# A change to a kernel

A Trainium2 kernel in raw Bass. Each change is traced through the code before it is run; then its result is given, and at the end why.

## The inputs

From the reference program:

~~~python
D_MODEL = 1024
BATCH = 1
SEQ = 256
DEPTH = 2
GRID_W = 64
CTX_LEN = 256
EPS = 1e-6
HEAD_DIM = 64
ATT_HEADS = D_MODEL // 128
ATT_KV_HEADS = ATT_HEADS // 4
ATT_GROUP = ATT_HEADS // ATT_KV_HEADS
WINDOW = 128
BLOCK = 128
ROPE_THETA = 10000.0
ATT_W = ATT_HEADS * HEAD_DIM
KV_W = ATT_KV_HEADS * HEAD_DIM
GLA_HEADS = D_MODEL // 256
GLA_DK = 64
GLA_DV = 64
GLA_LOWRANK = 16
GLA_TAU = 16.0
GLA_CHUNK = 64
GLA_KW = GLA_HEADS * GLA_DK
GLA_VW = GLA_HEADS * GLA_DV
CONV_CH = D_MODEL // 4
CONV_K = 3
MIX_W = ATT_W + GLA_VW + CONV_CH
IN_SIZES = (ATT_W, KV_W, KV_W, GLA_KW, GLA_KW, GLA_VW, GLA_VW, GLA_VW, GLA_LOWRANK, GLA_LOWRANK, CONV_CH, CONV_CH, CONV_CH)
IN_W = ATT_W + 2 * KV_W + 2 * GLA_KW + 3 * GLA_VW + 2 * GLA_LOWRANK + 3 * CONV_CH
D_FF = ((8 * D_MODEL // 3 + 127) // 128) * 128
N_EXPERTS = 8
TOP_K = 2
D_FF_EXPERT = D_FF // 2
N_DENSE = (DEPTH + 1) // 2
N_MOE = DEPTH // 2
kernel_name = 'hybrid_parallel_heads_dit_block'
F32 = jnp.float32
def setup_inputs(seed: int = 0) -> dict:
    key = jax.random.key(seed)
    ks = jax.random.split(key, 24)
    D = D_MODEL
    nrm = lambda k, shape, s: jax.random.normal(k, shape, F32) * s
    return {
        'x': nrm(ks[0], (BATCH, SEQ, D), 1.0),
        'c': nrm(ks[1], (BATCH, D), 1.0),
        'ctx': nrm(ks[2], (BATCH, CTX_LEN, D), 1.0),
        'c_ctx': nrm(ks[3], (D,), 1.0),
        'w_mod': nrm(ks[4], (DEPTH, D, 6 * D), 0.5 * D ** -0.5),
        'b_mod': nrm(ks[5], (DEPTH, 6 * D), 0.02),
        'norm1_g': 1.0 + nrm(ks[6], (DEPTH, D), 0.05),
        'norm2_g': 1.0 + nrm(ks[7], (DEPTH, D), 0.05),
        'w_in': nrm(ks[8], (DEPTH, D, IN_W), D ** -0.5),
        'w_out': nrm(ks[9], (DEPTH, MIX_W, D), MIX_W ** -0.5),
        'attn_sink': nrm(ks[10], (DEPTH, ATT_HEADS), 0.5),
        'gla_w2_f': nrm(ks[11], (DEPTH, GLA_LOWRANK, GLA_KW), GLA_LOWRANK ** -0.5),
        'gla_b_f': nrm(ks[12], (DEPTH, GLA_KW), 0.5),
        'gla_w2_b': nrm(ks[13], (DEPTH, GLA_LOWRANK, GLA_KW), GLA_LOWRANK ** -0.5),
        'gla_b_b': nrm(ks[14], (DEPTH, GLA_KW), 0.5),
        'gla_norm_g': 1.0 + nrm(ks[15], (DEPTH, GLA_DV), 0.05),
        'conv_w': nrm(ks[16], (DEPTH, CONV_K, CONV_CH), CONV_K ** -0.5),
        'ffn_w_gu': nrm(ks[17], (N_DENSE, D, 2 * D_FF), D ** -0.5),
        'ffn_w_down': nrm(ks[18], (N_DENSE, D_FF, D), D_FF ** -0.5),
        'router_w': nrm(ks[19], (N_MOE, D, N_EXPERTS), D ** -0.5),
        'expert_w_gu': nrm(ks[20], (N_MOE, N_EXPERTS, D, 2 * D_FF_EXPERT), D ** -0.5),
        'expert_w_down': nrm(ks[21], (N_MOE, N_EXPERTS, D_FF_EXPERT, D), D_FF_EXPERT ** -0.5),
        'final_norm_g': 1.0 + nrm(ks[22], (D,), 0.05),
    }
def setup_inputs(seed=0):
    import zlib
    import numpy as np
    out = dict(_drawn_inputs(seed))
    spreads = {}
    factors = {'attn_sink': 27.296, 'gla_norm_g': 3.801}
    for name, (base, spread) in spreads.items():
        noise = np.random.default_rng([zlib.crc32(name.encode()), seed]).standard_normal(out[name].shape)
        drawn = base * np.exp(spread * noise) if base else spread * noise
        out[name] = __import__('jax').numpy.asarray(drawn.astype(out[name].dtype))
    for name, factor in factors.items():
        out[name] = (out[name] * factor).astype(out[name].dtype)
    return out
~~~

## The kernel

This version passes the check below. Parts that the changes do not touch are left out, as marked.

~~~python
from contextlib import ExitStack
import numpy as np
import concourse.bass as bass
from concourse import mybir
F32 = mybir.dt.float32
F32R = mybir.dt.float32r
I32 = mybir.dt.int32
U32 = mybir.dt.uint32
ALU = mybir.AluOpType
ACT = mybir.ActivationFunctionType
AX = mybir.AxisListType
P = 128
D = 1024
KT = D // P
CTX, LAT = 256, 256
T = CTX + LAT
NTT = T // P
EPS = 1e-6
LAYERS = 2
HEADS, HD = 8, 64
AT = HEADS * HD // P
CH = 64
NCH = T // CH
GT = 2
TAU = 16.0
FM = 16
FJ = 11
NE = 8
# ... lines 29 to 32 left out
H = 3
PROJ, OUT, BLOCK = FM + 8, KT, 2 * FJ + KT
M0 = 16
SQ0 = 4
LA, LK, LQ, AK, SB, SC, SX, AQ = 0, 1, 3, 5, 6, 8, 10, 12
def build(nc, d, out):
    ctx = ExitStack()
    with ctx:
# ... lines 41 to 53 left out
        reset = sb("reset", [P, T])
# ... lines 55 to 64 left out
        w2 = sb("w2", [CH, LAYERS, GT * P])
        gla_b = sb("gla_b", [P, LAYERS, 2, GT])
# ... lines 67 to 82 left out
        decay = sb("decay", [P, 2, GT * NCH])
        gss = sb("gss", [P, NTT * 8])
# ... lines 85 to 89 left out
        pick = sb("pick", [P, 2, 2, NE])
        region = ExitStack()
        hhi = sb("hhi", [P, KT, T], F32R, region)
# ... lines 93 to 99 stand in the diff
        gb, gkp, gk = sq, xn, hf
        region = ExitStack()
        fhi = sb("fhi", [P, FJ, T], F32R, region)
# ... lines 103 to 119 left out
        before = sb("before", [P, P], F32, region)
# ... lines 121 to 129 left out
        la = sb("la", [CH, T], F32, region)
        lk = sb("lk", [P, GT, T], F32, region)
        lq = sb("lq", [P, GT, T], F32, region)
# ... lines 133 to 137 left out
        vt = sb("vt", [P, NTT, 384], F32, region)
        gate = sb("gate", [P, NTT, 512], F32, region)
        part = ExitStack()
        state = sb("state", [P, 2, NCH + 1, GT * CH], F32, part)
        am = sb("am", [P, 2, 4 * P], F32, part)
        go = sb("go", [P, NTT, 512], F32, part)
        part.close()
        asc = sb("asc", [P, 3072], F32, region)
        akz = sb("akz", [P, 2, T], F32, region)
        region.close()
# ... lines 148 to 153 stand in the diff
        rt2 = asc[:, 1024:2048]
        ps = ctx.enter_context(nc.psum_tensor("ps", [P, 8, 512], F32))
        def sem(name):
            return ctx.enter_context(nc.semaphore(name))
        def sems(name, n):
            return [sem(f"{name}{i}") for i in range(n)]
        landed = sems("landed", R)
# ... lines 161 to 167 stand in the diff
        c_done = sem("c_done")
        c_hi = sem("c_hi")
        const_in = sem("const_in")
# ... lines 171 to 189 stand in the diff
        abs_done = sems("abs_done", LAYERS)
        sp_ready = sems("sp_ready", LAYERS)
        d_ready = sems("d_ready", LAYERS)
        e_ready = sems("e_ready", LAYERS)
        e_used = sems("e_used", LAYERS)
        kt_done = sems("kt_done", LAYERS)
        kt_out = sems("kt_out", LAYERS)
        dec_ready = sems("dec_ready", LAYERS)
# ... lines 198 to 202 left out
        o_out = sems("o_out", LAYERS)
# ... lines 204 to 214 left out
        pT_out = sems("pT_out", LAYERS)
        pv_done = sems("pv_done", LAYERS)
        esk_ready = sems("esk_ready", LAYERS)
# ... lines 218 to 234 stand in the diff
        tope_ready = sem("tope_ready")
        lgT_done = sem("lgT_done")
        lgT_out = sem("lgT_out")
# ... lines 238 to 261 left out
        def proj_units(l):
            fm = [("fm", l, m) for m in range(FM)]
            return (fm[:5] + [("tv", l, i) for i in range(4)] + fm[5:10] + [("tg", l, i) for i in range(4)]
                    + fm[10:])
        START = mods(0, 0, M0)
# ... lines 267 to 275 left out
        PROJ_STAGE = [proj0, proj_units(1)]
# ... lines 277 to 279 left out
        V_PROJ = [len(START), len(stream0) + 2 * BLOCK]
# ... lines 281 to 361 left out
        def split_hi(act, v, cols, i=None):
            slot = v % R
            if i is None:
                act.wait_ge(landed[slot], 16 * (v // R + 1))
                if v >= H:
                    act.wait_ge(split_used, v - H + 1)
            else:
                act.wait_ge(landed[slot], i * (16 * BLOCK // R) + 16 * (v // R + 1))
                act.wait_ge(split_used, i * BLOCK + (v - H + 1))
            nc.scalar.activation(whi[:, v % H, 0:cols], raw[:, slot, 0:cols], ACT.Copy).then_inc(hi_ready, 1)
        def split_lo(dve, v, cols, i=None):
            dve.wait_ge(hi_ready, v + 1 if i is None else i * BLOCK + (v + 1))
            nc.vector.tensor_tensor(wlo[:, v % H, 0:cols], raw[:, v % R, 0:cols],
                                    whi[:, v % H, 0:cols].bitcast(F32), ALU.subtract).then_inc(lo_ready, 1)
        def x_ready(eng, n, k):
            if n == 0:
                if k == 0:
                    eng.wait_ge(x_in, 16)
            elif n in (1, 3):
                eng.wait_ge(x_mixed[n // 2], k + 1)
            elif n == 2:
                eng.wait_ge(down_out[0], 1 + KT + k + 1)
            else:
                eng.wait_ge(x_last, k + 1)
# ... lines 386 to 391 stand in the diff
            return CTX if l else 0
        def att_tiles(l):
# ... lines 394 to 398 left out
        def gla_reads(l):
            return range(2 if l else 0, NTT)
        @block.tensor
        def _(pe):
            def mod_unit(v):
# ... lines 404 to 413 left out
                for kk in range(2):
                    k = 2 * (q % 4) + kk
                    for w in (whi, wlo):
                        mm = nc.tensor.matmul(ps[0:4, 7, :], c_split[:, k, :], w[:, v % H, kk * 512:(kk + 1) * 512],
                                              start=(k == 0 and w is whi), stop=(k == KT - 1 and w is wlo))
                mm.then_inc(split_used, 1)
            turned = [0]
            def mod_turns(n):
                for g in range(turned[0], n):
# ... lines 423 to 427 left out
                    for m in range(4):
                        mm = nc.tensor.transpose(ps[:, MOD_BANK(g), 4 * m:4 * m + 4],
                                                 modrow[0:4, g % 2, m * P:(m + 1) * P], ident[0:4, 0:4])
                    mm.then_inc(modT_done, 1)
# ... lines 432 to 436 left out
            def fm_tile(v, outp, xh, xl, nk, norm=None):
                s = v % H
                for k in range(nk):
                    if norm is not None:
                        pe.wait_ge(hlo_done, KT * norm + k + 1)
                    mm = three(outp, whi[:, s, k * P:(k + 1) * P], wlo[:, s, k * P:(k + 1) * P],
# ... lines 443 to 448 left out
            def projection(l):
                def fm(v, f):
                    c0 = q_col(l) if f not in (LA, LK, LK + 1, AK) else 0
                    pe.wait_ge(lo_ready, v + 1)
                    if SX <= f - 2 < AQ:
                        pe.wait_ge(cx_out[l], f - 2 - SX + 1)
                    elif f >= 2:
                        pe.wait_ge(fm_out[l], f - 1 - (AQ - SX if f - 2 >= AQ else 0))
                    fm_tile(v, ps[:, f % 2, c0:T], lambda k: hhi[:, k, c0:T], lambda k: hlo[:, k, c0:T],
                            KT, norm=2 * l if f == LA else None).then_inc(split_used, 1)
                def tm(v, i, n, t0):
                    pe.wait_ge(lo_ready, v + 1)
                    s = v % H
                    for kk in range(2):
                        k = 2 * i + kk
                        for t in range(t0, NTT):
# ... lines 465 to 469 left out
                            mm = nc.tensor.matmul(o, hl, wh, start=False, stop=(k == KT - 1))
                    mm.then_inc(split_used, 1)
                for n, (kind, _l, m) in enumerate(PROJ_STAGE[l]):
# ... lines 473 to 478 stand in the diff
                        if m == 0:
                            pe.wait_ge(v_out[l], NTT)
# ... lines 481 to 483 left out
            def gla(l):
                reads = list(gla_reads(l))
                n_u = n_at = n_o = 0
# ... lines 487 to 509 stand in the diff
                    if dr == 0:
                        pe.wait_ge(zeroed[l], 1)
# ... lines 512 to 517 stand in the diff
                            for h in range(4):
                                p, hh = h // 2, h % 2
                                mm = nc.tensor.matmul(
                                    ps[CH * hh:CH * hh + CH, (6, 4)[n_u % 2], (2 * c + p) * CH:(2 * c + p + 1) * CH],
                                    gkt[:, t, c, h * CH:(h + 1) * CH], vt[:, t, P + h * CH:P + (h + 1) * CH],
                                    start=True, stop=True)
                        mm.then_inc(u_done[l], 1)
# ... lines 525 to 530 stand in the diff
                            mm = nc.tensor.matmul(ps[:, n_at % 2, 2 * p * P:2 * (p + 1) * P],
                                                  gkp[:, p, t * P:(t + 1) * P], gqp[:, :, p, t * P:(t + 1) * P],
                                                  start=True, stop=True)
# ... lines 534 to 542 stand in the diff
                        bank = 2 + n_o % 2
                        for h in range(4):
                            pv0 = P + h // 2 * P
# ... lines 546 to 548 left out
                        for ci, c in enumerate(gla_chunks(dr)):
                            for h in range(4):
                                p, hh = h // 2, h % 2
                                o0 = h * P + hh * CH
                                mm = nc.tensor.matmul(
# ... lines 554 to 557 left out
                        mm.then_inc(o_done[l], 1)
# ... lines 559 to 562 left out
                pe.wait_ge(st_ready[l], 4 * NTT)
                for f in range(GT):
                    for n, t in enumerate(reads):
                        mm = nc.tensor.transpose(ps[:, 4 + f, t * P:(t + 1) * P],
                                                 gb[:, n // 2, (n % 2) * 256 + f * P:(n % 2) * 256 + (f + 1) * P],
                                                 ident[:, :])
                    mm.then_inc(yT_done[l], 1)
            def attention(l):
                tiles = att_tiles(l)
                for j in range(AT + 1):
                    src = aq[:, j, CTX:T] if j < AT else ak[:, CTX:T]
                    mm = nc.tensor.matmul(ps[:, j // 2, (j % 2) * LAT:(j % 2) * LAT + LAT], rot[:, :], src,
                                          start=True, stop=True)
                mm.then_inc(rot_done[l], 1)
# ... lines 577 to 579 left out
                pe.wait_ge(mixlo[l], GT)
# ... lines 581 to 780 left out
        def _(act):
            done = [0]
            def then(ins):
                done[0] += 1
                ins.then_inc(act_order, 1)
                act.wait_ge(act_order, done[0])
            act.dma_start(c_raw[:, :], d["c"]).then_inc(c_in, 16)
            act.dma_start(xT[:, :, :], d["x"]).then_inc(x_in, 16)
            for name, dst in CONSTS(locals_=dict(
# ... lines 790 to 792 left out
                act.dma_start(dst[:], d[name]).then_inc(const_in, 16)
            def hi(v):
                split_hi(act, v, cols_of(v))
            def mod_rows(v):
                _kind, l, q = unit_of(v)
                if q % 4 == 3:
                    g = l * MODT // 4 + q // 4
                    act.wait_ge(split_used, v + 1)
# ... lines 801 to 809 left out
            def norm_scale(n):
# ... lines 811 to 813 left out
                nc.scalar.activation(rs[:, c0:T], rs[:, c0:T], ACT.Exp, scale=-0.5).then_inc(rs_ready, 1)
# ... lines 815 to 819 left out
            def projection(l):
                c0 = q_col(l)
                for n, (kind, _l, f) in enumerate(PROJ_STAGE[l]):
                    v = V_PROJ[l] + n
                    if kind == "fm" and not SX <= f < AQ:
                        act.wait_ge(split_used, v + 1)
                        src = ps[:, f % 2, :]
                        if f == LA:
                            dst, src = la[:, :], src[0:CH, :]
                        elif f < LQ:
                            dst = lk[:, f - LK, :]
                        elif f < AK:
                            dst, src = lq[:, f - LQ, c0:T], src[:, c0:T]
                        elif f == AK:
                            dst = ak[:, :]
                        elif f < SC:
                            dst, src = s_b[:, f - SB, c0:T], src[:, c0:T]
                        elif f < SX:
                            dst, src = s_c[:, f - SC, c0:T], src[:, c0:T]
                        else:
                            dst, src = aq[:, f - AQ, c0:T], src[:, c0:T]
                        nc.scalar.activation(dst, src, ACT.Copy).then_inc(fm_out[l], 1)
                    if kind == "tg" and f == 3:
                        act.wait_ge(split_used, v + 1)
                        for t in gla_reads(l):
                            nc.scalar.activation(gate[:, t, :], ps[:, 2 + t, :], ACT.Silu).then_inc(g_out[l], 1)
# ... lines 846 to 881 stand in the diff
                            act.wait_ge(u_done[l], NTT)
# ... lines 883 to 891 stand in the diff
                                v = V_GLA0 + 2 * (NTT * dr + step) + n
                                mod_rows(v)
                                hi(v + H)
                        if t in reads:
                            act.wait_ge(o_done[l], n_o + 1)
                            nc.scalar.activation(
                                go[:, t, 256 * dr:256 * dr + 256].rearrange("p (g b n) -> p g b n", b=2, n=CH),
# ... lines 899 to 904 stand in the diff
                nc.scalar.activation(gss[:, 0:n8], gss[:, 0:n8], ACT.Exp, scale=-0.5).then_inc(grs_ready[l], 1)
                c0 = q_col(l)
                act.wait_ge(yT_done[l], GT)
                for f in range(GT):
                    nc.scalar.activation(hhi[:, AT + f, c0:T], ps[:, 4 + f, c0:T], ACT.Copy,
                                         scale=gla_g[:, l:l + 1]).then_inc(mixhi[l], 1)
                act.wait_ge(conv_out[l], 2)
                for f in range(2):
                    nc.scalar.activation(hhi[:, AT + GT + f, c0:T], s_b[:, f, c0:T], ACT.Copy
                                         ).then_inc(mixhi[l], 1)
            def attention(l):
# ... lines 916 to 925 left out
                for i in range(n_items + 4):
                    if i >= 11 and i % 8 == 3:
                        tail((i - 11) // 8)
                    if i < n_items:
# ... lines 930 to 932 left out
                        nc.scalar.activation(prob[:, i % 3, 0:keys(i) * P], ps[:, i % 2, 0:keys(i) * P], ACT.Exp,
                                             bias=negm[:, i:i + 1], scale=HD ** -0.5,
                                             accum_out=psumrow[:, i:i + 1]).then_inc(p_ready[l], 1)
                        h = i % HEADS
                        nc.scalar.activation(esink[:, i:i + 1], sink[:, l, h:h + 1], ACT.Exp,
                                             bias=negm[:, i:i + 1]).then_inc(esk_ready[l], 1)
# ... lines 939 to 1038 left out
            for dst, name in ((slots, "slots"), (before, "before")):
                act.dma_start(dst[:], d[name]).then_inc(moe_const, 16)
# ... lines 1041 to 1048 left out
            nc.scalar.activation(gate2[:, :, 1:2], gate2[:, :, 0:1], ACT.Exp).then_inc(tope_ready, 1)
# ... lines 1050 to 1054 left out
        def _(pool):
            def norm_lo(n):
                c0 = first_col(n)
                for k in range(KT):
                    pool.wait_ge(hhi_done, KT * n + k + 1)
                    nc.gpsimd.tensor_tensor(hlo[:, k, c0:T], hf[:, k % 2, c0:T], hhi[:, k, c0:T].bitcast(F32),
                                            ALU.subtract).then_inc(hlo_done, 1)
            def ffn(l, blocks):
                c0 = q_col(l)
                with pool.Fori(0, blocks) as i:
                    for j in range(FJ):
                        pool.wait_ge(fhi_ready[l], i * FJ + (j + 1))
# ... lines 1067 to 1073 stand in the diff
                        ins = nc.gpsimd.memset(buf, 0.0)
                ins.then_inc(zeroed[l], 1)
                pool.wait_ge(y_ready[l], 1)
                for n in range(2):
                    ins = nc.gpsimd.memset(akz[CH * (1 - n):CH * (2 - n), n, :], 0.0)
                ins.then_inc(zeroed[l], 1)
# ... lines 1080 to 1087 left out
        def _(dve):
            V = nc.vector
            done = [0]
            def then(ins):
                done[0] += 1
                ins.then_inc(dve_order, 1)
                dve.wait_ge(dve_order, done[0])
# ... lines 1095 to 1097 left out
            def mods_in(n):
                for g in range(taken[0], n):
# ... lines 1100 to 1104 left out
                    V.tensor_tensor(mod[:, l, 8 * m:8 * m + 8], modsum[:, g % 2, :], b_mod[:, l, 8 * m:8 * m + 8],
                                    ALU.add).then_inc(mod_out, 1)
# ... lines 1107 to 1117 left out
            def norm_apply(n):
# ... lines 1119 to 1121 left out
                for k in range(KT):
# ... lines 1123 to 1125 left out
                    for kind, a, b in kinds_of(c0):
                        sh = 2 * (3 * KT * which + k) + kind
                        ins = V.tensor_scalar(hf[:, k % 2, a:b], xn[:, k % 2, a:b],
                                              gain[:, l, which, 2 * k + kind:2 * k + kind + 1],
                                              mod[:, l, sh:sh + 1], ALU.mult, ALU.add)
                        if kind == 1:
                            ins.then_inc(hf_ready, 1)
            def projection(l):
                c0 = q_col(l)
                for n, (kind, _l, f) in enumerate(PROJ_STAGE[l]):
                    v = V_PROJ[l] + n
                    if kind == "tv" and f == 3:
                        dve.wait_ge(split_used, v + 1)
                        for t in range(NTT):
                            V.tensor_copy(vt[:, t, :], ps[:, 2 + t, 0:384]).then_inc(v_out[l], 1)
                    if kind == "fm" and SX <= f < AQ:
                        g = f - SX
                        dve.wait_ge(split_used, v + 1)
# ... lines 1144 to 1147 left out
                        V.tensor_tensor(cx[:, g, s0:2, 1:LAT + 1],
                                        ps[:, f % 2, c0:T].rearrange("p (s n) -> p s n", n=LAT),
                                        s_c[:, g, c0:T].rearrange("p (s n) -> p s n", n=LAT),
                                        ALU.mult).then_inc(cx_out[l], 1)
# ... lines 1152 to 1159 stand in the diff
                dve.wait_ge(cx_out[l], g + 1)
                y = s_c[:, g, c0:T].rearrange("p (s n) -> p s n", n=LAT)
                then(V.tensor_scalar(y, cx[:, g, s0:2, 1:LAT + 1], conv_w[:, l, 1, g:g + 1], None, ALU.mult))
                then(V.scalar_tensor_tensor(y, cx[:, g, s0:2, 0:LAT], conv_w[:, l, 0, g:g + 1], y,
                                            ALU.mult, ALU.add))
                then(V.scalar_tensor_tensor(y, cx[:, g, s0:2, 2:LAT + 2], conv_w[:, l, 2, g:g + 1], y,
                                            ALU.mult, ALU.add))
                V.tensor_tensor(s_b[:, g, c0:T], s_c[:, g, c0:T], s_b[:, g, c0:T], ALU.mult
                                ).then_inc(conv_out[l], 1)
            def gla(l):
# ... lines 1170 to 1221 stand in the diff
                        if t in reads:
                            dve.wait_ge(at_done[l], n_at + 1)
                            if n_at:
                                dve.wait_ge(o_done[l], n_at)
                            V.copy_predicated(am[:, dr, :].rearrange("p (h n) -> p h n", n=P),
                                              gmask[:, dr:dr + 1, :].broadcast_to([P, 4, P]),
                                              ps[:, n_at % 2, :].rearrange("p (h n) -> p h n", n=P)
                                              ).then_inc(am_ready[l], 1)
                            n_at += 1
                        dve.wait_ge(u_done[l], n_u + 1)
                        for ci, c in enumerate(gla_chunks(dr)):
                            for p in range(GT):
                                col = p * NCH + 2 * t + c
                                ins = V.scalar_tensor_tensor(
                                    state[:, dr, 2 * step + ci + 1, p * CH:(p + 1) * CH],
                                    state[:, dr, 2 * step + ci, p * CH:(p + 1) * CH],
                                    decay[:, dr, col:col + 1],
                                    ps[:, (6, 4)[n_u % 2], (2 * c + p) * CH:(2 * c + p + 1) * CH],
                                    ALU.mult, ALU.add)
                            ins.then_inc(st_ready[l], 1)
                            dve.wait_ge(st_ready[l], 2 * n_u + ci + 1)
                        if l == 0:
                            for n in range(2):
# ... lines 1245 to 1250 stand in the diff
                sqv = gtt[:, :, :, :].rearrange("p a g t -> p (a g t)")[:, 0:512 * n]
                dve.wait_ge(o_out[l], 2 * n)
                then(V.tensor_tensor(sqv.rearrange("p (t n) -> p t n", t=n), o4, o4, ALU.mult))
                V.tensor_reduce(gss[:, 0:8 * n], sqv.rearrange("p (h n) -> p h n", n=CH), AX.X, ALU.add
                                ).then_inc(ss_ready[l], 1)
                then(V.tensor_tensor(o4, o4, gate[:, t0:NTT, :], ALU.mult))
                dve.wait_ge(grs_ready[l], 1)
                oh = o4.rearrange("p t (h n) -> p (t h) n", n=CH)
# ... lines 1259 to 1261 left out
                V.tensor_tensor(yv, o4[:, :, 0:256], o4[:, :, 256:512], ALU.add).then_inc(y_ready[l], 1)
# ... lines 1263 to 1267 left out
                for f in range(2):
                    dve.wait_ge(mixhi[l], GT + f + 1)
                    V.tensor_tensor(hlo[:, AT + GT + f, c0:T], s_b[:, f, c0:T],
                                    hhi[:, AT + GT + f, c0:T].bitcast(F32), ALU.subtract).then_inc(mixlo[l], 1)
            def attention(l):
# ... lines 1273 to 1275 left out
                dve.wait_ge(yT_done[l], GT)
# ... lines 1277 to 1287 left out
                for kv in range(2):
                    rows = slice(kv * HD, (kv + 1) * HD)
                    V.tensor_tensor(akz[rows, kv, CTX:T], rt1[rows, 0:LAT], rt2[rows, 0:LAT], ALU.add)
                    ins = V.tensor_copy(akz[rows, kv, 0:CTX], ak[rows, 0:CTX])
                ins.then_inc(akz_ready[l], 1)
# ... lines 1293 to 1530 left out
    reset = np.broadcast_to((np.arange(T) % CH != 0).astype(f32), (P, T))
# ... lines 1532 to 1552 left out
    fm, tv, tg, wo, w2 = [], [], [], [], []
# ... lines 1554 to 1556 left out
        la = np.concatenate([w[:, 2048:2064], z, w[:, 2064:2080], z, np.zeros((D, 64), w.dtype)], 1)
# ... lines 1558 to 1560 left out
        for dst, c in ((tv, np.r_[640:768, 1280:1536]), (tg, np.r_[1536:2048])):
# ... lines 1562 to 1601 left out
~~~

## The check

Each version is built for the chip and then run in the instruction-level simulator with its race detector on. The run must end, and the outputs must be finite and agree with the reference within bounds. A version can fail by a data race, a semaphore race, a deadlock, NaN or inf, wrong values, a read of memory that it has not written, or a refusal by the build. The simulator fills memory that was never written with NaN and refuses most reads of bytes that still belong to an earlier tile.

## Change 1, to the kernel above

~~~diff
--- before.py
+++ after.py
@@ -93,7 +93,6 @@
         hlo = sb("hlo", [P, KT, T], F32R, region)
         region.close()
         gtt = sb("gtt", [P, 2, GT, T])
-        gt1, gt2 = gtt[:, 0, :, :], gtt[:, 1, :, :]
         gqp = sb("gqp", [P, 2, GT, T])
         gqb = sb("gqb", [P, 2, GT, T])
         gkt = sb("gkt", [P, NTT, 2, GT * P])
@@ -148,6 +147,9 @@
         region = ExitStack()
         outT = sb("outT", [P, KT, LAT], F32, region)
         region.close()
+        gtf = go[:, :, :].rearrange("p (a g) t -> p a g t", a=2)
+        gt1 = [gtf[:, 0, :, :], gtt[:, 0, :, :]]
+        gt2 = [gtf[:, 1, :, :], gtt[:, 1, :, :]]
         prob = asc[:, 0:1536].rearrange("p (s n) -> p s n", s=3)
         probT = asc[:, 1536:2560].rearrange("p (s n) -> p s n", s=2)
         rt1 = asc[:, 0:1024]
@@ -161,7 +163,6 @@
         hi_ready = sem("hi_ready")
         lo_ready = sem("lo_ready")
         split_used = sem("split_used")
-        mod_done = sem("mod_done")
         modrow_out = sem("modrow_out")
         modT_done = sem("modT_done")
         mod_out = sem("mod_out")
@@ -171,19 +172,15 @@
         x_in = sem("x_in")
         c_in = sem("c_in")
         init_done = sem("init_done")
-        gain_ready = sem("gain_ready")
         sq_ready = sem("sq_ready")
         sumsq_done = sem("sumsq_done")
         rs_ready = sem("rs_ready")
         hf_ready = sem("hf_ready")
         hhi_done = sem("hhi_done")
         hlo_done = sem("hlo_done")
-        fm_done = sems("fm_done", LAYERS)
         fm_out = sems("fm_out", LAYERS)
         cx_out = sems("cx_out", LAYERS)
-        v_done = sems("v_done", LAYERS)
         v_out = sems("v_out", LAYERS)
-        g_done = sems("g_done", LAYERS)
         g_out = sems("g_out", LAYERS)
         conv_out = sems("conv_out", LAYERS)
         z_done = sems("z_done", LAYERS)
@@ -218,17 +215,14 @@
         pn_ready = sems("pn_ready", LAYERS)
         akz_ready = sems("akz_ready", LAYERS)
         zeroed = sems("zeroed", LAYERS)
+        z_out = sems("z_out", LAYERS)
         ahi_ready = sems("ahi_ready", LAYERS)
         alo_ready = sems("alo_ready", LAYERS)
-        proj_done = sems("proj_done", LAYERS)
         x_mixed = sems("x_mixed", LAYERS)
-        gate_done = sems("gate_done", LAYERS)
-        up_done = sems("up_done", LAYERS)
         sg_ready = sems("sg_ready", LAYERS)
         fh_ready = sems("fh_ready", LAYERS)
         fhi_ready = sems("fhi_ready", LAYERS)
         flo_ready = sems("flo_ready", LAYERS)
-        down_done = sems("down_done", LAYERS)
         down_out = sems("down_out", LAYERS)
         lg_done = sem("lg_done")
         topd_ready = sem("topd_ready")
@@ -386,6 +380,8 @@
         def MOD_BANK(g):
             g_gla = MODT // 4 - 1
             return 5 if g < M0 // 4 else 6 if g < g_gla else 5 if g < g_gla + GLA_MODS // 4 else 2
+        def projected(eng, l):
+            eng.wait_ge(split_used, V_PROJ[l] + len(PROJ_STAGE[l]))
         def first_col(n):
             return CTX if n >= 3 else 0
         def q_col(l):
@@ -473,6 +469,14 @@
                     v = V_PROJ[l] + n
                     if kind == "fm":
                         fm(v, m)
+                        if m == AQ:
+                            pe.wait_ge(g_out[l], len(list(gla_reads(l))))
+                            for dr in range(2):
+                                for p in range(GT):
+                                    nc.tensor.matmul(ps[:, 2 + 2 * dr + p, :],
+                                                     w2[32 * dr:32 * dr + 32, l, p * P:(p + 1) * P],
+                                                     la[32 * dr:32 * dr + 32, :], start=True, stop=True
+                                                     ).then_inc(z_done[l], 1)
                     elif kind == "tv":
                         tm(v, m, 384, 0)
                     elif kind == "tg":
@@ -487,23 +491,14 @@
                 for dr in range(2):
                     if dr == 0:
                         pe.wait_ge(fm_out[l], 14)
-                        pe.wait_ge(cx_out[l], 2)
-                        pe.wait_ge(v_out[l], NTT)
-                        pe.wait_ge(g_out[l], len(reads))
-                    else:
-                        pe.wait_ge(o_out[l], len(reads))
-                    for p in range(GT):
-                        nc.tensor.matmul(ps[:, 2 * dr + p, :], w2[32 * dr:32 * dr + 32, l, p * P:(p + 1) * P],
-                                         la[32 * dr:32 * dr + 32, :], start=True, stop=True
-                                         ).then_inc(z_done[l], 1)
                     if dr and l == 0:
                         pe.wait_ge(mod_out, MODT // 4 + GLA_MODS // 8 - 1)
-                    pe.wait_ge(e_used[l], 4 * dr + 4)
+                    pe.wait_ge(e_used[l], 4 * dr + 1)
                     if dr:
                         pe.wait_ge(st_ready[l], 2 * NTT)
                     for p in range(GT):
                         for t in range(NTT):
-                            mm = nc.tensor.transpose(ps[:, 4 + p, t * P:(t + 1) * P], gk[:, p, t * P:(t + 1) * P],
+                            mm = nc.tensor.transpose(ps[:, 4 * dr + p, t * P:(t + 1) * P], gk[:, p, t * P:(t + 1) * P],
                                                      ident[:, :])
                         mm.then_inc(kt_done[l], 1)
                     pe.wait_ge(kt_out[l], GT * (dr + 1))
@@ -512,6 +507,8 @@
                         if l == 0:
                             pe.wait_ge(mod_out, MODT // 4 - 1)
                     for step, t in enumerate(gla_tiles(dr)):
+                        if n_u == 1:
+                            pe.wait_ge(z_out[l], 1)
                         if n_u >= 2:
                             pe.wait_ge(st_ready[l], 2 * (n_u - 1))
                         for c in range(2):
@@ -525,6 +522,7 @@
                         n_u += 1
                         if t not in reads:
                             continue
+                        pe.wait_ge(e_used[l], 4 * dr + 3)
                         if n_at >= 2:
                             pe.wait_ge(am_ready[l], n_at - 1)
                         for p in range(GT):
@@ -534,9 +532,12 @@
                         mm.then_inc(at_done[l], 1)
                         n_at += 1
                         if l == 0:
+                            if n_at == 1:
+                                pe.wait_ge(z_out[l], 1)
                             for n in range(2):
                                 mod_unit(V_GLA0 + 2 * (n_u - 1) + n)
                         pe.wait_ge(am_ready[l], n_at)
+                        pe.wait_ge(e_used[l], 4 * dr + 4)
                         pe.wait_ge(st_ready[l], 8 * dr + 2 * step + 1)
                         if n_o >= 2:
                             pe.wait_ge(o_out[l], n_o - 1)
@@ -846,36 +847,46 @@
                     if kind == "mod":
                         mod_rows(v)
                     hi(v + H)
+                    if kind == "fm" and f == AQ + 1:
+                        logits_abs(l, 0)
+                        softplus(l, 0)
+                    if kind == "fm" and f == AQ + 2:
+                        key_exp(l, 0)
+                    if kind == "fm" and f == AQ + 3:
+                        ref_exps(l, 0)
+            def logits_abs(l, dr):
+                for p in range(GT):
+                    act.wait_ge(z_done[l], 2 * dr + p + 1)
+                    nc.scalar.activation(gt1[dr][:, p, :], ps[:, 2 + 2 * dr + p, :], ACT.Abs,
+                                         bias=gla_b[:, l, dr, p:p + 1]).then_inc(abs_done[l], 1)
+            def softplus(l, dr):
+                act.wait_ge(abs_done[l], GT * (dr + 1))
+                then(nc.scalar.activation(gt1[dr], gt1[dr], ACT.Exp, scale=-1.0))
+                nc.scalar.activation(gt1[dr], gt1[dr], ACT.Ln, bias=1.0).then_inc(sp_ready[l], 1)
+            def key_exp(l, dr):
+                act.wait_ge(d_ready[l], 2 * dr + 1)
+                if dr:
+                    act.wait_ge(kt_done[l], GT)
+                nc.scalar.activation(gk[:, :, :], gt2[dr], ACT.Exp, scale=1.0 / TAU).then_inc(e_ready[l], 1)
+                last = 0 if dr else CH - 1
+                nc.scalar.activation(decay[:, dr, :],
+                                     gb[:, :, :].rearrange("p g (c n) -> p (g c) n", n=CH)[:, :, last],
+                                     ACT.Exp, scale=1.0 / TAU).then_inc(dec_ready[l], 1)
+            def ref_exps(l, dr):
+                act.wait_ge(d_ready[l], 2 * dr + 2)
+                nc.scalar.activation(gt1[dr], gt2[dr], ACT.Exp, scale=1.0 / TAU).then_inc(e_ready[l], 1)
+                act.wait_ge(e_ready[l], 4 * dr + 2)
+                nc.scalar.activation(gt2[dr], gt2[dr], ACT.Exp, scale=-1.0 / TAU).then_inc(e_ready[l], 1)
+            def query_exp(l, dr):
+                act.wait_ge(e_used[l], 4 * dr + 3)
+                nc.scalar.activation(gt1[dr], gb[:, :, :], ACT.Exp, scale=1.0 / TAU).then_inc(e_ready[l], 1)
             def gla(l):
                 reads = list(gla_reads(l))
                 n_o = 0
                 for dr in range(2):
-                    if dr:
-                        act.wait_ge(e_used[l], 4)
-                        act.wait_ge(kt_done[l], GT)
-                    for p in range(GT):
-                        act.wait_ge(z_done[l], 2 * dr + p + 1)
-                        nc.scalar.activation(gt1[:, p, :], ps[:, 2 * dr + p, :], ACT.Abs,
-                                             bias=gla_b[:, l, dr, p:p + 1]).then_inc(abs_done[l], 1)
-                    act.wait_ge(abs_done[l], GT * (dr + 1))
-                    then(nc.scalar.activation(gt1[:, :, :], gt1[:, :, :], ACT.Exp, scale=-1.0))
-                    nc.scalar.activation(gt1[:, :, :], gt1[:, :, :], ACT.Ln, bias=1.0).then_inc(sp_ready[l], 1)
-                    act.wait_ge(d_ready[l], 2 * dr + 1)
-                    nc.scalar.activation(gt1[:, :, :], gt2[:, :, :], ACT.Exp, scale=1.0 / TAU
-                                         ).then_inc(e_ready[l], 1)
-                    nc.scalar.activation(gk[:, :, :], gt2[:, :, :], ACT.Exp, scale=-1.0 / TAU
-                                         ).then_inc(e_ready[l], 1)
-                    act.wait_ge(e_used[l], 4 * dr + 1)
-                    nc.scalar.activation(gt1[:, :, :], gb[:, :, :], ACT.Exp, scale=1.0 / TAU
-                                         ).then_inc(e_ready[l], 1)
-                    last = 0 if dr else CH - 1
-                    nc.scalar.activation(decay[:, dr, :],
-                                         gb[:, :, :].rearrange("p g (c n) -> p (g c) n", n=CH)[:, :, last],
-                                         ACT.Exp, scale=1.0 / TAU).then_inc(dec_ready[l], 1)
-                    act.wait_ge(d_ready[l], 2 * dr + 2)
-                    act.wait_ge(e_used[l], 4 * dr + 2)
-                    nc.scalar.activation(gk[:, :, :], gt2[:, :, :], ACT.Exp, scale=1.0 / TAU
-                                         ).then_inc(e_ready[l], 1)
+                    if dr == 0:
+                        projected(act, l)
+                        logits_abs(l, 1)
                     for p in range(GT):
                         act.wait_ge(kt_done[l], 2 * dr + p + 1)
                         if dr and p == 0:
@@ -883,9 +894,12 @@
                         for c in range(2):
                             rows = slice(c * CH, (c + 1) * CH)
                             ins = nc.scalar.activation(gkt[rows, :, c, p * P:(p + 1) * P],
-                                                       ps[rows, 4 + p, :].rearrange("p (t n) -> p t n", t=NTT),
+                                                       ps[rows, 4 * dr + p, :].rearrange("p (t n) -> p t n", t=NTT),
                                                        ACT.Copy)
                         ins.then_inc(kt_out[l], 1)
+                    query_exp(l, dr)
+                    if dr == 0:
+                        softplus(l, 1)
                     for step, t in enumerate(gla_tiles(dr)):
                         if l == 0:
                             for n in range(2):
@@ -899,6 +913,10 @@
                                 ps[:, 2 + n_o % 2, :].rearrange("p (g b n) -> p g b n", g=2, n=CH)[:, :, ::3, :],
                                 ACT.Copy).then_inc(o_out[l], 1)
                             n_o += 1
+                        if dr == 0 and step == 1:
+                            key_exp(l, 1)
+                        if dr == 0 and step == 2:
+                            ref_exps(l, 1)
                 act.wait_ge(ss_ready[l], 1)
                 n8 = 8 * len(reads)
                 then(nc.scalar.activation(gss[:, 0:n8], gss[:, 0:n8], ACT.Ln, bias=epsc[:, 0:1], scale=1.0 / CH))
@@ -1067,7 +1085,7 @@
                         nc.gpsimd.tensor_tensor(flo[:, j, c0:T], hf[:, j % 2, c0:T], fhi[:, j, c0:T].bitcast(F32),
                                                 ALU.subtract).then_inc(flo_ready[l], 1)
             def zeros(l):
-                pool.wait_ge(z_done[l], 1)
+                projected(pool, l)
                 for n in range(2):
                     rows = slice(CH * (1 - n), CH * (2 - n))
                     for buf in (gqp[rows, n, :, :], gqb[rows, n, :, :], gkt[rows, :, n, :]):
@@ -1152,8 +1170,59 @@
                     lo(v + H)
                     if kind == "mod":
                         mod_step(v)
-                    if kind == "fm" and AQ < f <= AQ + 2:
-                        conv(l, f - AQ - 1)
+                    if kind == "fm" and AQ <= f < AQ + 2:
+                        conv(l, f - AQ)
+                    if kind == "fm" and f == AQ + 1:
+                        logits_min(l, 0)
+                        log_decay(l, 0)
+                    if kind == "fm" and f == AQ + 2:
+                        decayed_keys(l, 0)
+                    if kind == "fm" and f == AQ + 3:
+                        ref_keys(l, 0)
+            def chunks(x):
+                return x.rearrange("p g (c n) -> p (g c) n", n=CH)
+            def logits_min(l, dr):
+                for p in range(GT):
+                    dve.wait_ge(abs_done[l], 2 * dr + p + 1)
+                    ins = V.tensor_scalar(gt2[dr][:, p, :], ps[:, 2 + 2 * dr + p, :], gla_b[:, l, dr, p:p + 1], 0.0,
+                                          ALU.add, ALU.min)
+                    if p == GT - 1 and dr:
+                        ins.then_inc(z_out[l], 1)
+                        dve.wait_ge(z_out[l], 1)
+                    else:
+                        then(ins)
+            def log_decay(l, dr):
+                dve.wait_ge(sp_ready[l], dr + 1)
+                then(V.tensor_tensor(gt2[dr], gt2[dr], gt1[dr], ALU.subtract))
+                if dr:
+                    dve.wait_ge(dec_ready[l], 1)
+                for p in range(GT):
+                    if dr == 0:
+                        o, m, x = gb[:, p, :], reset[:, :], gt2[dr][:, p, :]
+                    else:
+                        o, m, x = gb[:, p, ::-1], reset[:, :], gt2[dr][:, p, ::-1]
+                    then(V.tensor_tensor_scan(o, m, x, 0.0, ALU.mult, ALU.add))
+                last = 0 if dr else CH - 1
+                gbc = chunks(gb[:, :, :])
+                V.tensor_tensor(chunks(gt2[dr]), gbc[:, :, last:last + 1].broadcast_to([P, GT * NCH, CH]), gbc,
+                                ALU.subtract).then_inc(d_ready[l], 1)
+            def decayed_keys(l, dr):
+                dve.wait_ge(e_ready[l], 4 * dr + 1)
+                V.tensor_tensor(gk[:, :, :], gk[:, :, :], lk[:, :, :], ALU.mult).then_inc(e_used[l], 1)
+                ref = CH // 2 if dr == 0 else CH - 1 - CH // 2
+                gbc = chunks(gb[:, :, :])
+                V.tensor_tensor(chunks(gt2[dr]), gbc, gbc[:, :, ref:ref + 1].broadcast_to([P, GT * NCH, CH]),
+                                ALU.subtract).then_inc(d_ready[l], 1)
+            def ref_keys(l, dr):
+                dve.wait_ge(e_ready[l], 4 * dr + 3)
+                V.tensor_tensor(gkp[:, :, :], gt2[dr], lk[:, :, :], ALU.mult).then_inc(e_used[l], 1)
+            def queries(l, dr, dst):
+                c0 = q_col(l)
+                for n in range(2):
+                    rows = slice(CH * n, CH * (n + 1))
+                    ins = V.scalar_tensor_tensor(dst[rows, n, :, c0:T], gt1[dr][rows, :, c0:T], HD ** -0.5,
+                                                 lq[rows, :, c0:T], ALU.mult, ALU.mult)
+                ins.then_inc(e_used[l], 1)
             def conv(l, g):
                 c0 = q_col(l)
                 s0 = c0 // CTX
@@ -1170,52 +1239,19 @@
                 reads = list(gla_reads(l))
                 c0 = q_col(l)
                 n_at = 0
-                def chunks(x):
-                    return x[:, :, :].rearrange("p g (c n) -> p (g c) n", n=CH)
                 then(V.memset(am[:, :, :], 0.0))
                 then(V.memset(state[:, :, 0, :], 0.0))
                 for dr in range(2):
-                    for p in range(GT):
-                        dve.wait_ge(abs_done[l], 2 * dr + p + 1)
-                        if dr and p == 0:
-                            dve.wait_ge(e_ready[l], 4)
-                        then(V.tensor_scalar(gt2[:, p, :], ps[:, 2 * dr + p, :], gla_b[:, l, dr, p:p + 1], 0.0,
-                                             ALU.add, ALU.min))
-                    dve.wait_ge(sp_ready[l], dr + 1)
-                    then(V.tensor_tensor(gt2[:, :, :], gt2[:, :, :], gt1[:, :, :], ALU.subtract))
-                    if dr:
-                        dve.wait_ge(dec_ready[l], 1)
-                    for p in range(GT):
-                        if dr == 0:
-                            o, m, x = gb[:, p, :], reset[:, :], gt2[:, p, :]
-                        else:
-                            o, m, x = gb[:, p, ::-1], reset[:, :], gt2[:, p, ::-1]
-                        then(V.tensor_tensor_scan(o, m, x, 0.0, ALU.mult, ALU.add))
-                    ref = CH // 2 if dr == 0 else CH - 1 - CH // 2
-                    last = 0 if dr else CH - 1
-                    V.tensor_tensor(chunks(gt2), chunks(gb),
-                                    chunks(gb)[:, :, ref:ref + 1].broadcast_to([P, GT * NCH, CH]), ALU.subtract
-                                    ).then_inc(d_ready[l], 1)
-                    dve.wait_ge(e_ready[l], 4 * dr + 1)
-                    if dr:
+                    if dr == 0:
+                        projected(dve, l)
+                    else:
+                        ref_keys(l, dr)
                         dve.wait_ge(o_done[l], len(reads))
-                    for n in range(2):
-                        rows = slice(CH * n, CH * (n + 1))
-                        ins = V.scalar_tensor_tensor(gqp[rows, n, :, c0:T], gt1[rows, :, c0:T], HD ** -0.5,
-                                                     lq[rows, :, c0:T], ALU.mult, ALU.mult)
-                    ins.then_inc(e_used[l], 1)
-                    dve.wait_ge(e_ready[l], 4 * dr + 2)
-                    V.tensor_tensor(gkp[:, :, :], gk[:, :, :], lk[:, :, :], ALU.mult).then_inc(e_used[l], 1)
-                    V.tensor_tensor(chunks(gt2), chunks(gb)[:, :, last:last + 1].broadcast_to([P, GT * NCH, CH]),
-                                    chunks(gb), ALU.subtract).then_inc(d_ready[l], 1)
-                    dve.wait_ge(e_ready[l], 4 * dr + 3)
-                    for n in range(2):
-                        rows = slice(CH * n, CH * (n + 1))
-                        ins = V.scalar_tensor_tensor(gqb[rows, n, :, c0:T], gt1[rows, :, c0:T], HD ** -0.5,
-                                                     lq[rows, :, c0:T], ALU.mult, ALU.mult)
-                    ins.then_inc(e_used[l], 1)
+                    queries(l, dr, gqp)
+                    if dr == 0:
+                        logits_min(l, 1)
                     dve.wait_ge(e_ready[l], 4 * dr + 4)
-                    V.tensor_tensor(gk[:, :, :], gk[:, :, :], lk[:, :, :], ALU.mult).then_inc(e_used[l], 1)
+                    queries(l, dr, gqb)
                     dve.wait_ge(dec_ready[l], dr + 1)
                     for step, t in enumerate(gla_tiles(dr)):
                         n_u = NTT * dr + step
@@ -1245,6 +1281,10 @@
                                 v = V_GLA0 + 2 * n_u + n
                                 lo(v + H)
                                 mod_step(v)
+                        if dr == 0 and step == 0:
+                            log_decay(l, 1)
+                        if dr == 0 and step == 2:
+                            decayed_keys(l, 1)
                 n = len(reads)
                 t0 = reads[0]
                 o4 = go[:, t0:NTT, :]
~~~

### Trace

1. Hunks in order.
- `gt1`/`gt2` become lists: index 0 views `go`, index 1 views `gtt`.
- Sems `mod_done`, `gain_ready`, `fm_done`, `v_done`, `g_done`, `proj_done`, `gate_done`, `up_done`, `down_done` go; `z_out` arrives, with the helper `projected`.
- PE: all four z matmuls move behind `fm(v, AQ)`, banks 2..5. Key transposes use banks `4 * dr + p`. `e_used` and `z_out` waits are re-placed.
- ACT: abs, softplus, key, reference and query exponentials become helpers; direction 0's run in projection, all but the query exponential, and direction 1's key and reference exponentials inside direction 0's steps.
- Pool: `zeros` waits on `projected`.
- DVE: `conv` comes one tile earlier; matching helpers; `gla` shortened.

2. Shapes. `go` is [P,4,512]; `"p (a g) t -> p a g t", a=2` gives [P,2,2,512], so `gtf[:, 0, :, :]` is [P,2,512], like `gtt[:, 0, :, :]`. `chunks` now rearranges an AP directly, and `gb[:, :, :]` is passed as one. Nothing is allocated. No visible line uses a removed semaphore; the left-out ones cannot be checked.

3. What shares bytes with `gtt`? `hhi` and `hlo` take 16 KiB each and close before `gtt`, `gqp`, `gqb`, `gkt`, 8 KiB each, so these four may overlay them. The projection reads `hhi`/`hlo` to its last unit. Direction 0 therefore must not touch them early: its projection work uses `go`, `gb` (sq), `gk` (hf), `gkp` (xn). First `gtt` write: ACT `logits_abs(l, 1)`, behind `projected(act, l)`. First `gqp` write: DVE behind `projected(dve, l)`; Pool zeros behind `projected(pool, l)`. ACT's `gkt` writes follow its own wait. Each PE unit increments `split_used` on its last matmul, and matmuls complete in order, so the count covers the reads.

4. Are hf, xn and sq free at f=13..15? PE's first tile waits `hlo_done` through KT, hence Pool has read hf. ACT passes `z_done`, which follows that on PE; DVE passes `abs_done`. Ordered.

5. `go` bytes. State is 9216 B and am 4096 B, so `go` starts at 13312 in the part; akz, 12288..16384, overlaps it. Layer 1's first write there follows z_done[1], later on PE than layer 0's score and down matmuls. Inside one layer Pool zeroes akz after `y_ready`. Other regions' left-out tensors cannot be placed; none of the visible ones is live then.

6. When is `go` overwritten by outputs? ACT's copy waits `o_done[l] >= n_o+1`, and PE issued that product after `e_used >= 4`. The fourth increment is `queries(l, 0, gqb)`, last reader of gt1[0]; gt2[0]'s last reader was `ref_keys`, the second. Closed for tile 0 in layer 0 and tile 2 in layer 1.

7. z banks. `tv` left banks 2..5 after `v_out` 4, awaited at tg 0; gates leave after `g_out` 4 (2 in layer 1), awaited before z. `la` is read: the f=11 tile waited `fm_out >= 10`, above 1. The dropped `cx_out >= 2` is covered by f=13, which waits `13-2-10+1 = 2`. Banks 0 and 1 are free for the dr=0 transposes at `fm_out >= 14`.

8. Reuse of z banks. dr=1 z lies in 4 and 5. u number 0 goes to bank 6; u number 1 goes to bank 4 and waits `z_out` 1. That increment is on the p=1 min, after `abs_done` 4 and after p=0 completed through `then`. Bank 5 takes mod turns inside GLA; `n_at == 1` waits `z_out` before the first `mod_unit`. Could a turn reach bank 5 in projection? Groups below `g_gla` use bank 6 after START, and `mod_out >= MODT // 4 - 1` before the u loop agrees with the last group coming later; the turning lines are left out. Output banks 2 and 3 wait `e_used` 4, after both min passes. ACT reads z bank p while DVE reads only the bank whose abs is finished: no collision.

9. dr=1 transposes in banks 4, 5: `st_ready >= 8` frees u bank 4 and the `mod_out` wait frees 5. dr=0 transposes in 0, 1: `kt_out >= 2` precedes the first score product in bank 0.

10. `e_ready` and `e_used` by hand, dr=0. key_exp gives ready 1; decayed_keys used 1 and rewrites gt2 after ACT's read. ref_exps gives 2, 3, with the in-place exponential behind `e_ready >= 2`. ref_keys used 2; gqp used 3; query_exp waits 3, gives 4; gqb used 4. dr=1 repeats as 5..8. The PE waits match: transposes 1/5, scores 3/7, outputs 4/8. d_ready: log_decay 1/3, decayed_keys 2/4, as awaited.

11. Does early dr=1 work overwrite live dr=0 data? `gb` is rescanned after step 0: ACT's decay read is behind `dec_ready >= 1`, its query read behind `e_ready >= 4`, both passed by DVE. `gk`: key_exp(1) waits `kt_done >= 2`, and `d_ready` 3 follows DVE's multiply. `gkp`: ref_keys(1) follows the last `at_done` wait (4, or 2 in layer 1). `gqp` and `gqb` wait for all `o_done`. `decay` uses separate halves. `gkt` keeps its `u_done >= NTT` wait.

12. Same-engine reads on DVE: both mins complete before log_decay, the subtract and each scan go through `then`, and gb is complete before decayed_keys. On ACT softplus waits `abs_done` and then its own Exp. The Vector page of the Trainium skill says the DRAIN makes no such read safe; here each one has a wait.

13. Cycles in projection? ACT at 13 has issued `hi(v + H)` before waiting on z; PE issued z behind tile 12. DVE at 13 needs sp_ready 1. ACT at 14 needs d_ready 1, DVE at 14 needs e_ready 1; at 15 the same with 2 and 3. No wait points forward.

14. Cycles in GLA? ACT: abs(1), kt copies (PE needs used 1, already given), query_exp (used 3 from DVE), softplus(1). DVE: gqp, min(1), wait ready 4. PE's `z_out` needs only min(1). DVE after step 0 needs sp_ready 2, given before ACT's steps. ACT step 1 needs d_ready 3, after DVE step 0; DVE after step 2 needs ready 5, from ACT step 1; ACT step 2 needs d_ready 4 after having issued its `hi` and output copy, which DVE step 2 may need. PE step 3 needs am_ready 4, st_ready 7 and o_out 2; DVE and ACT both reach those. Then used 5 is given, transposes run, ACT reaches query_exp(1) and used 7 comes from DVE without it. In layer 1, steps 0 and 1 skip scores, yet `n_u == 1` still waits `z_out`.

15. `conv(l, 0)` at f=12 follows cx of f=10, waits `cx_out` 1, and needs s_b 0. DVE's `split_used` wait for f=10 follows PE's `fm_out` waits through 8 on earlier tiles (f=9 waits 8), which cover s_b tiles 6 and 7. s_c 0 is tile 8, the ninth increment: f=10 waits 9. conv 1 needs s_c 1, tenth: f=11 waits 10. Covered.

16. Values: key factor exp((last-b)/TAU), gkp exp(-(b-ref)/TAU), gqp exp((b-ref)/TAU), gqb exp(b/TAU): same formulas, new order only.

17. Weighing: no fault is found. The riskiest new access is scratch laid in `go` and then overwritten by output copies, closed by `pe.wait_ge(e_used[l], 4 * dr + 4)`; next is z in banks 4 and 5, closed by the `z_out` waits. What remains is in left-out lines: the mod turning and other regions' tensors. The forecast is a pass.

Verdict before the run: it passes the check (chance of passing: 85 in 100).

### Result

The version passed the check.

## Why change 1 passed

A near version failed with a data race:

~~~text
PsumBankConflict: PSUM bank conflict (core 0): DVE READ(ps) and the earlier PE WRITE(ps) both use PSUM bank 5, partitions 0-31, and nothing orders them: the earlier instruction is PE instruction #850 and engine DVE is only synchronized with PE instructions through #824.
Prior Instruction I-2048 :  PE Matmult out=[dt.float32@ps_set+2572:[[4096, 128], [1, 4]]] in=[dt.float32@ident_set:[[128, 4], [1, 4]], dt.float32@modrow_set+896:[[1024, 4], [1, 128]]] start_tensor_calc=True stop_tensor_calc=True is_transpose=True tile_size=(32, 128) tile_position=(0, 0)  update:S[modT_done]++1
[cut]
~~~

From that version to this one:

~~~diff
--- before.py
+++ after.py
@@ -164,5 +164,4 @@
         lo_ready = sem("lo_ready")
         split_used = sem("split_used")
-        mod_done = sem("mod_done")
         modrow_out = sem("modrow_out")
         modT_done = sem("modT_done")
@@ -174,5 +173,4 @@
         c_in = sem("c_in")
         init_done = sem("init_done")
-        gain_ready = sem("gain_ready")
         sq_ready = sem("sq_ready")
         sumsq_done = sem("sumsq_done")
@@ -181,5 +179,4 @@
         hhi_done = sem("hhi_done")
         hlo_done = sem("hlo_done")
-        fm_done = sems("fm_done", LAYERS)
         fm_out = sems("fm_out", LAYERS)
         cx_out = sems("cx_out", LAYERS)
@@ -222,5 +219,4 @@
         ahi_ready = sems("ahi_ready", LAYERS)
         alo_ready = sems("alo_ready", LAYERS)
-        proj_done = sems("proj_done", LAYERS)
         x_mixed = sems("x_mixed", LAYERS)
         sg_ready = sems("sg_ready", LAYERS)
@@ -228,5 +224,4 @@
         fhi_ready = sems("fhi_ready", LAYERS)
         flo_ready = sems("flo_ready", LAYERS)
-        down_done = sems("down_done", LAYERS)
         down_out = sems("down_out", LAYERS)
         lg_done = sem("lg_done")
@@ -538,4 +533,6 @@
                         n_at += 1
                         if l == 0:
+                            if n_at == 1:
+                                pe.wait_ge(z_out[l], 1)
                             for n in range(2):
                                 mod_unit(V_GLA0 + 2 * (n_u - 1) + n)
~~~

The easiest place to break is PSUM bank 5. The direction 1 logits for p=1 go to `ps[:, 2 + 2 * dr + p, :]`, which is bank 5, already during the projection. DVE reads them late, in `logits_min(l, 1)`. In layer 0 the mod turns of the GLA steps also write bank 5, through `MOD_BANK(g)`.

The other `z_out` wait, under `if n_u == 1:`, comes too late for that: `n_u` and `n_at` are both 1 when PE reaches the first `mod_unit`, and the `n_u == 1` test is met only at the next step. The line that holds is `pe.wait_ge(z_out[l], 1)` under `if n_at == 1:`. `z_out` is raised by the p=1 min, which itself waits for `abs_done` 4, so both the ACT and the DVE reads of the bank are over.

The near version lacks exactly this wait. Its message names a PE transpose at `ps_set+2572`; 2572 = 5 * 512 + 12, so bank 5, m=3. DVE was synchronized only through PE #824, and the transpose is #850. The DVE read is likely the p=1 min; the message does not print it.

The rule comes from the message, and the PSUM page agrees: two engines on one bank and quadrant must be ordered, whichever columns they touch. Neither version was run on a chip (not run).

The trace in hindsight. The forecast was right. Step 8 decided it: it placed direction 1 logits in banks 4 and 5, saw that mod turns take bank 5, and closed this with the `n_at == 1` wait, the very line the near version lacks. Step 8 left the turning lines open; the near message confirms that a turn does write bank 5, and the pass shows no conflict in the simulated run. Steps 2 and 5 also rested on left-out lines, for removed names and for other tensors over `go`; the pass settles these for the build and the simulator only.

To carry over. When a matmul into PSUM is issued earlier and read later, list every other writer of that bank in between, on each layer's path, and check that a wait on the last read stands before the first of them; a wait placed one loop step later does not cover it.
